# A change to a kernel

A Trainium2 kernel in Tile for eight cores. Each change is traced through the code before it is run; then its result is given, and at the end why.

## The inputs

From the reference program:

~~~python
D_MODEL = 1024
BATCH = 1
SEQ = 512
DEPTH = 2
PLE_DIM = 256
N_MIXERS = 2
N_FOX_LAYERS = (DEPTH + 1) // 2
N_DIL_LAYERS = DEPTH // 2
FOX_HEADS = 16
FOX_HEAD_DIM = D_MODEL // FOX_HEADS
FOX_WIDTH = FOX_HEADS * FOX_HEAD_DIM
FOX_IN = 4 * FOX_WIDTH + FOX_HEADS
QUERY_BLOCK = 128
FORGET_BIAS_CENTER = 2.0
DIL_PATTERN = ((128, 1), (512, 4), (2048, 16))
DIL_GROUPS = len(DIL_PATTERN)
DIL_HEADS_PER_GROUP = 8
DIL_HEAD_DIM = D_MODEL // DIL_HEADS_PER_GROUP
DIL_HEADS = DIL_GROUPS * DIL_HEADS_PER_GROUP
DIL_QKV = DIL_HEADS * DIL_HEAD_DIM
DIL_WIDTH = DIL_HEADS_PER_GROUP * DIL_HEAD_DIM
DIL_IN = 3 * DIL_QKV + DIL_WIDTH
ALIBI_MAX_EXP = 8.0
RMS_EPS = 1e-6
kernel_name = "fox_dilated_hybrid_trunk"
_drawn_inputs = setup_float32
def setup_float32(seed: int = 0) -> dict:
    key = jax.random.key(0)
    ks = jax.random.split(key, 14)
    f32 = jnp.float32
    nrm = lambda k, shape, fan_in: jax.random.normal(k, shape, f32) * fan_in ** -0.5
    return {
        "x": jax.random.normal(ks[0], (BATCH, SEQ, D_MODEL), f32),
        "p": jax.random.normal(ks[1], (DEPTH, BATCH, SEQ, PLE_DIM), f32),
        "fox_norm": 1.0 + 0.02 * jax.random.normal(ks[2], (N_FOX_LAYERS, D_MODEL), f32),
        "fox_w_in": nrm(ks[3], (N_FOX_LAYERS, D_MODEL, FOX_IN), D_MODEL),
        "fox_b_f": FORGET_BIAS_CENTER + 0.5 * jax.random.normal(ks[4], (N_FOX_LAYERS, FOX_HEADS), f32),
        "fox_w_out": nrm(ks[5], (N_FOX_LAYERS, FOX_WIDTH, D_MODEL), FOX_WIDTH),
        "dil_norm": 1.0 + 0.02 * jax.random.normal(ks[6], (N_DIL_LAYERS, D_MODEL), f32),
        "dil_w_in": nrm(ks[7], (N_DIL_LAYERS, D_MODEL, DIL_IN), D_MODEL),
        "dil_w_out": nrm(ks[8], (N_DIL_LAYERS, DIL_WIDTH, D_MODEL), DIL_WIDTH),
        "ple_w_up": nrm(ks[9], (DEPTH, PLE_DIM, D_MODEL), PLE_DIM),
        "ple_w_gate": nrm(ks[10], (DEPTH, D_MODEL, D_MODEL), D_MODEL),
        "final_norm": 1.0 + 0.02 * jax.random.normal(ks[11], (D_MODEL,), f32),
    }
def setup_float32(seed=0):
    import zlib
    import numpy as np
    out = dict(_drawn_inputs(seed))
    spreads = {}
    factors = {'fox_norm': 7.237, 'dil_norm': 8.0, 'final_norm': 2.831}
    for name, (base, spread) in spreads.items():
        noise = np.random.default_rng([zlib.crc32(name.encode()), seed]).standard_normal(out[name].shape)
        drawn = base * np.exp(spread * noise) if base else spread * noise
        out[name] = __import__('jax').numpy.asarray(drawn.astype(out[name].dtype))
    for name, factor in factors.items():
        out[name] = (out[name] * factor).astype(out[name].dtype)
    return out
def setup_inputs():
    return {k: jnp.asarray(v).astype(jnp.bfloat16) for k, v in setup_float32(0).items()}
~~~

## The kernel

This version passes the check below.

~~~python
import numpy as np
import ml_dtypes
from concourse import mybir
import concourse.bass as bass
BF = mybir.dt.bfloat16
HF = mybir.dt.float16
F32 = mybir.dt.float32
ACT = mybir.ActivationFunctionType
OP = mybir.AluOpType
ET = mybir.EngineType
GROUPS = [list(range(8))]
EPS = 1e-6
NEG = -1e30
def input_shard_spec():
    return {}
def _dil_bias():
    slopes = 2.0 ** (-8.0 * np.arange(1, 25, dtype=np.float64) / 24.0)
    i = np.arange(128)[:, None]
    j = np.arange(128)[None, :]
    tab = np.zeros((8, 128, 9, 128), np.float32)
    for c in range(8):
        for b in range(7):
            d = 4 * (i - j) + 3 - b
            tab[c, :, b] = np.where((d >= 0) & (d <= 128), -slopes[c] * d, NEG)
        d = 4 * (i - j)
        tab[c, :, 7] = np.where(d >= 0, -slopes[8 + c] * d, NEG)
        tab[c, :, 8] = np.where((d >= 0) & (d % 16 == 0), -slopes[16 + c] * d, NEG)
    return tab.reshape(8 * 128, 9 * 128)
def kernel(tc, ins, outs):
    nc = tc.nc
    out = outs[0]
    eye = np.eye(128, dtype=np.float32)
    tri = np.triu(np.ones((128, 128), np.float32))
    causal = np.where(tri.T > 0, 0.0, NEG)
    cst_b = nc.inline_tensor(np.concatenate([eye, causal, tri], axis=1).astype(ml_dtypes.bfloat16), name="cst_b")
    sel = np.zeros((6, 2, 128), np.float32)
    sel[0:3, 0] = 1.0
    sel[3:6, 1] = 1.0
    cst_s = nc.inline_tensor(sel.reshape(6, 256).astype(ml_dtypes.bfloat16), name="cst_s")
    dil_tab = nc.inline_tensor(_dil_bias(), name="dil_tab")
    def after(dma, gate):
        if gate is not None:
            tc.add_manual_dep(dma.ins, gate.ins.name, mybir.DependencyInfo(mybir.DependencyClass.Sync, mybir.DependencyReason.DATA), reason="keep the DMA queues free for the exchange")
        return dma
    with (
        tc.sbuf_pool(name="sb", bufs=1) as sb,
        tc.sbuf_pool(name="wk", bufs=2) as wk,
        tc.psum_pool(name="pp", bufs=8) as pp,
        tc.manual_schedule(engines={ET.SP, ET.PE, ET.Activation, ET.DVE, ET.Pool}),
    ):
        def bank(shape, dt, name):
            return pp.tile(shape, dt, name=name, tag="bank")
        x = sb.tile([128, 4, 1024], BF, name="x", tag="x")
        xsrc = ins["x"][0].rearrange("(t p) c -> t p c", p=128)
        cb = sb.tile([128, 384], BF, name="cb")
        gl = sb.tile([8, 128], BF, name="gl")
        nc.scalar.dma_start(out=x[:, 0, :], in_=xsrc[0])
        nc.scalar.dma_start(out=cb[:], in_=cst_b[:, :])
        identb, maskb = cb[:, 0:128], cb[:, 128:256]
        nc.scalar.dma_start(out=gl[:], in_=ins["fox_norm"][0].rearrange("(k p) -> k p", p=128))
        pid = nc.sync.partition_id()
        res, half = pid // 2, (pid % 2) * 64
        fsrc = ins["fox_w_in"][0, :, 0:4096].rearrange("(kt p) (s c) -> p kt s c", p=128, c=1024)
        fsrc2 = ins["fox_w_in"][0].rearrange("(kt p) c -> p kt c", p=128)
        wf = [sb.tile([128, 8, 128], BF, name=f"wf{s}") for s in range(4)]
        wff = sb.tile([128, 8, 2], BF, name="wff")
        def load_wf(s):
            nc.sync.dma_start(out=wf[s][:], in_=fsrc[:, :, s, bass.ds(pid * 128, 128)])
        selb = sb.tile([6, 2, 128], BF, name="selb")
        nc.scalar.dma_start(out=selb[:], in_=cst_s[:, :].rearrange("p (h c) -> p h c", h=2))
        load_wf(1)
        for t in range(1, 4):
            nc.sync.dma_start(out=x[:, t, :], in_=xsrc[t])
        nc.sync.dma_start(out=wff[:], in_=fsrc2[:, :, bass.ds(pid * 2 + 4096, 2)])
        bfb = sb.tile([128, 2], BF, name="bfb")
        nc.sync.dma_start(out=bfb[:], in_=ins["fox_b_f"][0:1, bass.ds(pid * 2, 2)].to_broadcast([128, 2]))
        load_wf(0)
        load_wf(2)
        load_wf(3)
        xs = sb.tile([64, 1024], BF, name="xs")
        psh = [sb.tile([64, 256], BF, name=f"psh{i}") for i in range(2)]
        wo, wg, wu = [], [], []
        def load_layer(i, w_out):
            nc.sync.dma_start(out=psh[i][:], in_=ins["p"][i, 0].rearrange("(i r) c -> i r c", r=4)[bass.ds(half, 64), bass.ds(res, 1), :])
            u = sb.tile([128, 2, 1024], BF, name=f"wu{i}", tag="wu")
            nc.sync.dma_start(out=u[:], in_=ins["ple_w_up"][i].rearrange("(kt p) c -> p kt c", p=128))
            a = sb.tile([128, 8, 1024], BF, name=f"wo{i}", tag="wo")
            asrc = w_out[0].rearrange("(kt p) c -> p kt c", p=128)
            g = sb.tile([128, 8, 1024], BF, name=f"wg{i}", tag="wg")
            gsrc = ins["ple_w_gate"][i].rearrange("(kt p) c -> p kt c", p=128)
            for d, s in ((a, asrc), (g, gsrc)):
                for q in range(4):
                    nc.sync.dma_start(out=d[:, 2 * q:2 * q + 2, :], in_=s[:, 2 * q:2 * q + 2, :])
            wo.append(a), wg.append(g), wu.append(u)
        nc.sync.dma_start(out=xs[:], in_=ins["x"][0].rearrange("(i r) c -> i r c", r=4)[bass.ds(half, 64), bass.ds(res, 1), :])
        load_layer(0, ins["fox_w_out"])
        gd = sb.tile([16, 128], BF, name="gd")
        nc.sync.dma_start(out=gd[0:8, :], in_=ins["dil_norm"][0].rearrange("(k p) -> k p", p=128))
        nc.sync.dma_start(out=gd[8:16, :], in_=ins["final_norm"][:].rearrange("(k p) -> k p", p=128))
        mhalf = sb.tile([128, 4], F32, name="mhalf")
        nc.gpsimd.memset(mhalf[:], -0.5)
        onesb = sb.tile([128, 512], BF, name="onesb")
        nc.vector.memset(onesb[:], 1.0)
        warm = sb.tile([128, 1], F32, name="warm")
        nc.scalar.activation(warm[:], mhalf[:, 0:1], ACT.Exp)
        onesf = sb.tile([128, 128], F32, name="onesf")
        nc.gpsimd.memset(onesf[:], 1.0)
        epsf = sb.tile([1, 64], F32, name="epsf")
        nc.gpsimd.memset(epsf[:], 1024 * EPS)
        v_sb = sb.tile([128, 4, 2, 65], HF, name="v_sb")
        nc.gpsimd.memset(v_sb[:, :, :, 64:65], 1.0)
        vd = sb.tile([128, 4, 3, 129], HF, name="vd")
        nc.gpsimd.memset(vd[:, :, :, 128:129], 2.0)
        identf = sb.tile([128, 128], F32, name="identf")
        nc.gpsimd.tensor_copy(identf[:], identb)
        identh = sb.tile([128, 128], HF, name="identh")
        nc.gpsimd.tensor_copy(identh[:], identb)
        trif = sb.tile([128, 128], F32, name="trif")
        nc.gpsimd.tensor_copy(trif[:], cb[:, 256:384])
        def spin(n):
            scr = bank([128, 512], F32, "spin")
            for _ in range(n):
                nc.tensor.matmul(scr[:], lhsT=onesb[:, 0:128], rhs=onesb[:], start=True, stop=True, skip_group_check=True)
        spin(5)
        gp = bank([128, 8], BF, "gps")
        nc.tensor.transpose(gp[:], gl[:], identb[0:8, 0:8])
        gfox32 = sb.tile([128, 8], F32, name="gfox32")
        nc.vector.tensor_copy(gfox32[:], gp[:])
        gsc = sb.tile([128, 8], F32, name="gsc")
        gda = sb.tile([128, 8], F32, name="gda")
        ghi = sb.tile([128, 8], F32, name="ghi")
        glo = sb.tile([128, 8], F32, name="glo")
        nc.vector.tensor_scalar(gsc[:], gfox32[:], 2097153.0, None, OP.mult)
        nc.vector.tensor_tensor(gda[:], gsc[:], gfox32[:], OP.subtract)
        nc.vector.tensor_tensor(ghi[:], gsc[:], gda[:], OP.subtract)
        nc.vector.tensor_tensor(glo[:], gfox32[:], ghi[:], OP.subtract)
        whi = [sb.tile([128, 8, 128], HF, name=f"whi{s}", tag=f"hT{s}") for s in range(2)]
        wlo = [sb.tile([128, 8, 128], HF, name=f"wlo{s}", tag=f"hT{2+s}") for s in range(2)]
        def g_on_pool(dst, src, g, k0, k1):
            nc.gpsimd.tensor_tensor(dst[:, k0:k1], src[:, k0:k1], g[:, k0:k1].unsqueeze(2).to_broadcast([128, k1 - k0, 128]), OP.mult)
        ss = sb.tile([128, 5], F32, name="ss")
        rstd = sb.tile([128, 4], F32, name="rstd")
        msq = sb.tile([128, 4], F32, name="msq")
        hrstd = sb.tile([128, 4], F32, name="hrstd")
        xT = sb.tile([128, 8, 512], BF, name="xT", tag="xT")
        def xtrans(t, j0=0, j1=8):
            tp = bank([128, j1 - j0, 128], BF, "tp")
            for j in range(j0, j1):
                nc.tensor.transpose(tp[:, j - j0, :], x[:, t, 128 * j:128 * j + 128], identb)
            return tp
        kps = bank([128, 512], F32, "kps")
        def kmm(t):
            ts = slice(t * 128, (t + 1) * 128)
            for part in range(2):
                for kt in range(8):
                    nc.tensor.matmul(kps[:, ts], lhsT=(whi, wlo)[part][1][:, kt, :], rhs=xT[:, kt, ts],
                                     start=t == 0 and kt == 0 and part == 0, stop=kt == 7 and part == 1, skip_group_check=True)
        def junk():
            return wk.tile([128, 1024], BF, name="junk", tag="sm", bufs=4)
        tp0 = xtrans(0)
        nc.scalar.activation(junk()[:], x[:, 0, :], ACT.Square, accum_out=ss[:, 0:1])
        nc.vector.tensor_copy(xT[:, :, 0:128], tp0[:])
        g_on_pool(wlo[1], wf[1], glo, 0, 8)
        for kt in range(8):
            nc.vector.tensor_scalar(whi[1][:, kt, :], wf[1][:, kt, :], ghi[:, kt:kt + 1], None, OP.mult)
        tp1 = xtrans(1)
        nc.scalar.activation(junk()[:], x[:, 1, :], ACT.Square, accum_out=ss[:, 1:2])
        nc.vector.tensor_copy(xT[:, :, 128:256], tp1[:])
        kmm(0)
        tp2 = xtrans(2)
        nc.scalar.activation(junk()[:], x[:, 2, :], ACT.Square, accum_out=ss[:, 2:3])
        nc.vector.tensor_copy(xT[:, :, 256:384], tp2[:])
        kmm(1)
        tp3 = [xtrans(3, 0, 4), xtrans(3, 4, 8)]
        nc.scalar.activation(junk()[:, 0:512], x[:, 3, 0:512], ACT.Square, accum_out=ss[:, 3:4])
        nc.vector.tensor_tensor_reduce(junk()[:, 0:512], x[:, 3, 512:1024], x[:, 3, 512:1024], 1.0, 0.0, OP.mult, OP.add, ss[:, 4:5])
        nc.scalar.copy(xT[:, 0:4, 384:512], tp3[0][:])
        nc.vector.tensor_copy(xT[:, 4:8, 384:512], tp3[1][:])
        nc.vector.tensor_tensor(ss[:, 3:4], ss[:, 3:4], ss[:, 4:5], OP.add)
        nc.vector.tensor_scalar(msq[:], ss[:, 0:4], 1.0 / 1024, EPS, OP.mult, OP.add)
        wfh = sb.tile([128, 8, 2], HF, name="wfh")
        nc.gpsimd.tensor_tensor(wfh[:], wff[:], gfox32[:].unsqueeze(2).to_broadcast([128, 8, 2]), OP.mult)
        nc.gpsimd.tensor_tensor(rstd[:], msq[:], mhalf[:], OP.pow)
        fps = bank([128, 4, 2], F32, "fps")
        kmm(2)
        for t in range(4):
            for kt in range(8):
                nc.tensor.matmul(fps[:, t, :], lhsT=xT[:, kt, t * 128:(t + 1) * 128], rhs=wfh[:, kt, :],
                                 start=t == 0 and kt == 0, stop=kt == 7, skip_group_check=True)
        kmm(3)
        for kt in range(8):
            nc.vector.tensor_scalar(whi[0][:, kt, :], wf[0][:, kt, :], ghi[:, kt:kt + 1], None, OP.mult)
        for kt in range(5):
            nc.scalar.activation(wlo[0][:, kt, :], wf[0][:, kt, :], ACT.Copy, scale=glo[:, kt:kt + 1])
        g_on_pool(wlo[0], wf[0], glo, 5, 8)
        wv = [sb.tile([128, 8, 128], HF, name=f"wvz{s}") for s in range(2)]
        for s in range(2):
            g_on_pool(wv[s], wf[2 + s], gfox32, 0, 8)
        y = sb.tile([128, 4, 2], F32, name="y")
        nc.vector.tensor_tensor(y[:], fps[:], rstd[:].unsqueeze(2).to_broadcast([128, 4, 2]), OP.mult)
        nc.vector.tensor_tensor(y[:], y[:], bfb[:].unsqueeze(1).to_broadcast([128, 4, 2]), OP.add)
        mn = sb.tile([128, 8], F32, name="mn")
        yf = y[:].rearrange("p t h -> p (t h)")
        nc.vector.scalar_tensor_tensor(mn[:], yf, -1.0, yf, OP.mult, OP.min)
        ee = sb.tile([128, 8], F32, name="ee")
        nc.scalar.activation(ee[:], mn[:], ACT.Exp)
        ll = sb.tile([128, 8], F32, name="ll")
        nc.scalar.activation(ll[:], ee[:], ACT.Ln, bias=1.0)
        nc.scalar.activation(warm[:], ll[:, 0:1], ACT.Exp, scale=-1.0)
        lf = sb.tile([128, 4, 2], F32, name="lf")
        pre = sb.tile([128, 2, 2], F32, name="pre")
        qps = bank([128, 512], F32, "qps")
        def qmm(part, k0, k1):
            for kt in range(k0, k1):
                nc.tensor.matmul(qps[:], lhsT=(whi, wlo)[part][0][:, kt, :], rhs=xT[:, kt, :], start=kt == 0 and part == 0, stop=kt == 7 and part == 1)
        r3 = sb.tile([128, 4, 3], BF, name="r3")
        rr = sb.tile([128, 4], F32, name="rr")
        nc.vector.tensor_copy(r3[:, :, 0], rstd[:])
        nc.vector.tensor_tensor(rr[:], rstd[:], r3[:, :, 0], OP.subtract)
        nc.vector.tensor_copy(r3[:, :, 1], rr[:])
        nc.vector.tensor_tensor(r3[:, :, 2], rr[:], r3[:, :, 1], OP.subtract)
        nc.vector.tensor_scalar(hrstd[:], rstd[:], 0.5, None, OP.mult)
        qmm(0, 0, 4)
        rtp = bank([3, 512], BF, "rtp")
        for t in range(4):
            nc.tensor.transpose(rtp[:, t * 128:(t + 1) * 128], r3[:, t, :], identb)
        rT = sb.tile([3, 512], BF, name="rT")
        nc.vector.tensor_copy(rT[:], rtp[:])
        nc.vector.scalar_tensor_tensor(lf[:].rearrange("p t h -> p (t h)"), yf, 0.0, ll[:], OP.min, OP.subtract)
        nc.vector.tensor_tensor(pre[:, 0], lf[:, 0], lf[:, 1], OP.add)
        nc.vector.tensor_tensor(pre[:, 1], pre[:, 0], lf[:, 2], OP.add)
        qmm(0, 4, 8)
        rb_ps = bank([128, 512], F32, "rb")
        nc.tensor.matmul(rb_ps[:], lhsT=onesb[0:3, 0:128], rhs=rT[:], start=True, stop=True)
        cps = bank([128, 4, 2], F32, "cps")
        nc.tensor.matmul(cps[:].rearrange("p t h -> p (t h)"), lhsT=trif[:], rhs=lf[:].rearrange("p t h -> p (t h)"), start=True, stop=False, skip_group_check=True)
        nc.tensor.matmul(cps[:, 1, :], lhsT=onesf[:], rhs=lf[:, 0, :], start=False, stop=True, skip_group_check=True)
        nc.tensor.matmul(cps[:, 2:4, :].rearrange("p t h -> p (t h)"), lhsT=onesf[:], rhs=pre[:].rearrange("p t h -> p (t h)"), start=False, stop=True, skip_group_check=True)
        rbc = sb.tile([128, 512], F32, name="rbc")
        nc.vector.tensor_copy(rbc[:], rb_ps[:])
        c3 = sb.tile([128, 4, 2, 3], BF, name="c3")
        cr = sb.tile([128, 4, 2], F32, name="cr")
        nc.vector.tensor_scalar(c3[:, :, :, 0], cps[:], -1.0, None, OP.mult)
        nc.vector.scalar_tensor_tensor(cr[:], cps[:], -1.0, c3[:, :, :, 0], OP.mult, OP.subtract)
        nc.vector.tensor_copy(c3[:, :, :, 1], cr[:])
        nc.vector.tensor_tensor(c3[:, :, :, 2], cr[:], c3[:, :, :, 1], OP.subtract)
        kf = sb.tile([128, 512], F32, name="kf")
        nc.vector.tensor_tensor(kf[:], kps[:], rbc[:], OP.mult)
        qmm(1, 0, 4)
        ctp = bank([6, 512], BF, "ctp")
        for t in range(4):
            nc.tensor.transpose(ctp[:, t * 128:(t + 1) * 128], c3[:, t].rearrange("p h k -> p (h k)"), identb)
        cT = sb.tile([6, 512], BF, name="cT")
        nc.scalar.copy(cT[:], ctp[:])
        qmm(1, 4, 8)
        qf = sb.tile([128, 512], F32, name="qf")
        nc.vector.scalar_tensor_tensor(qf[:], qps[:], 0.125, rbc[:], OP.mult, OP.mult)
        ncb = sb.tile([128, 2, 512], F32, name="ncb", tag="ncb")
        for h in range(2):
            cp = bank([128, 512], F32, "np_")
            nc.tensor.matmul(cp[:], lhsT=selb[:, h, :], rhs=cT[:], start=True, stop=True)
            if h == 0:
                nc.vector.tensor_copy(ncb[:, h, :], cp[:])
            else:
                nc.scalar.copy(ncb[:, h, :], cp[:])
        sz = sb.tile([128, 4, 128], F32, name="sz")
        gated = sb.tile([128, 4, 128], HF, name="gated")
        gT = sb.tile([128, 512], HF, name="gT")
        prs, pTs, sps, vps, ops_ = {}, {}, {}, {}, {}
        def vz(t):
            vp = bank([128, 2, 128], F32, "vp")
            for s in range(2):
                for kt in range(8):
                    nc.tensor.matmul(vp[:, s, :], lhsT=xT[:, kt, t * 128:(t + 1) * 128], rhs=wv[s][:, kt, :], start=s == 0 and kt == 0, stop=kt == 7, skip_group_check=True)
            vps[t] = vp
        def vz_out(t):
            vp = vps[t]
            nc.scalar.activation(v_sb[:, t, :, 0:64], vp[:, 0, :].rearrange("p (h d) -> p h d", h=2), ACT.Copy, scale=rstd[:, t:t + 1])
            nc.scalar.activation(sz[:, t, :], vp[:, 1, :], ACT.Tanh, scale=hrstd[:, t:t + 1])
        def vz_gate(t):
            nc.vector.scalar_tensor_tensor(sz[:, t, :], sz[:, t, :], 1.0, vps[t][:, 1, :], OP.add, OP.mult)
            nc.gpsimd.tensor_scalar(sz[:, t, :], sz[:, t, :], hrstd[:, t:t + 1], None, OP.mult)
        def scores(t):
            n = 128 * (t + 1)
            sp = [bank([128, 512], F32, "sp") for _ in range(2)]
            for h in range(2):
                hs = slice(64 * h, 64 * h + 64)
                nc.tensor.matmul(sp[h][:, 0:n], lhsT=qf[hs, t * 128:(t + 1) * 128], rhs=kf[hs, 0:n], start=True, stop=False)
            for h in range(2):
                nc.tensor.matmul(sp[h][:, n - 128:n], lhsT=identb, rhs=maskb, start=False, stop=True)
            sps[t] = sp
        def softmax(t):
            n = 128 * (t + 1)
            for h in range(2):
                sm = wk.tile([128, 512], F32, name="sm", tag="sm", bufs=4)
                mx = wk.tile([128, 1], F32, name="mx", bufs=4)
                nc.vector.tensor_tensor_reduce(sm[:, 0:n], sps[t][h][:, 0:n], ncb[:, h, 0:n], -1.0, 3e38, OP.add, OP.min, mx[:])
                pr = wk.tile([128, 512], HF, name="pr", tag="pr", bufs=8)
                nc.scalar.activation(pr[:, 0:n], sm[:, 0:n], ACT.Exp, bias=mx[:], scale=-1.0)
                prs[t, h] = pr
        def ptrans(t, act=False):
            n = 128 * (t + 1)
            pT = wk.tile([128, 2, 512], HF, name="pT", tag="pT", bufs=4)
            for h in range(2):
                tp = bank([128, 512], HF, "tph")
                for b in range(t + 1):
                    nc.tensor.transpose(tp[:, b * 128:(b + 1) * 128], prs[t, h][:, b * 128:(b + 1) * 128], identh[:])
                (nc.scalar.copy if act and h else nc.vector.tensor_copy)(pT[:, h, 0:n], tp[:, 0:n])
            pTs[t] = pT
        def pv(t):
            op = bank([128, 2, 65], F32, "op")
            for h in range(2):
                for b in range(t + 1):
                    nc.tensor.matmul(op[:, h, :], lhsT=pTs[t][:, h, b * 128:(b + 1) * 128], rhs=v_sb[:, b, h, :], start=h == 0 and b == 0, stop=b == t, skip_group_check=True)
            ops_[t] = op
        def gate_o(t):
            op = ops_[t]
            rd = wk.tile([128, 2], F32, name="rd")
            nc.vector.reciprocal(rd[:], op[:, :, 64])
            for h in range(2):
                nc.vector.scalar_tensor_tensor(gated[:, t, 64 * h:64 * h + 64], op[:, h, 0:64], rd[:, h:h + 1], sz[:, t, 64 * h:64 * h + 64], OP.mult, OP.mult)
        def gtrans(t):
            tp = bank([128, 128], HF, "tg")
            nc.tensor.transpose(tp[:], gated[:, t, :], identh[:])
            nc.scalar.copy(gT[:].rearrange("p (r i) -> p r i", r=4)[:, :, 32 * t:32 * t + 32], tp[:].rearrange("p (i r) -> p r i", r=4))
        def tail_pre(i, residual):
            hp = [bank([128, 4, 64], F32, "hp") for _ in range(2)]
            residual(hp)
            tp = bank([128, 2, 64], BF, "tpl")
            for kk in range(2):
                nc.tensor.transpose(tp[:, kk, :], psh[i][:, kk * 128:(kk + 1) * 128], identb[0:64, 0:64])
            if i == 0:
                spin(1)
            pT = sb.tile([128, 2, 64], BF, name=f"plT{i}")
            nc.vector.tensor_copy(pT[:], tp[:])
            up = bank([128, 8, 64], F32, "up")
            for j in range(8):
                for kk in range(2):
                    nc.tensor.matmul(up[:, j, :], lhsT=wu[i][:, kk, 128 * j:128 * j + 128], rhs=pT[:, kk, :], start=j == 0 and kk == 0, stop=kk == 1, skip_group_check=True)
            ups = sb.tile([128, 8, 64], F32, name="ups")
            nc.vector.tensor_scalar(ups[:], up[:], 0.5, None, OP.mult)
            return hp, ups
        def tail_post(i, ga, hp, ups):
            h1b = sb.tile([128, 8, 64], BF, name="h1b")
            gps = [bank([128, 4, 64], F32, "gp") for _ in range(2)]
            def gmm(kh):
                for jo in range(8):
                    for k in range(4 * kh, 4 * kh + 4):
                        nc.tensor.matmul(gps[jo // 4][:, jo % 4, :], lhsT=wg[i][:, k, 128 * jo:128 * jo + 128], rhs=h1b[:, k, :], start=k == 0 and jo % 4 == 0, stop=k == 7, skip_group_check=True)
            for j in range(8):
                for kt in range(8):
                    nc.tensor.matmul(hp[j // 4][:, j % 4, :], lhsT=wo[i][:, kt, 128 * j:128 * j + 128], rhs=ga[:, kt, :], start=False, stop=kt == 7, skip_group_check=True)
                if j == 3:
                    nc.scalar.copy(h1b[:, 0:4, :], hp[0][:])
            nc.vector.tensor_copy(h1b[:, 4:8, :], hp[1][:])
            gmm(0)
            gmm(1)
            th = sb.tile([128, 8, 64], F32, name="th")
            h2 = sb.tile([128, 8, 64], F32, name=f"h2_{i}")
            sq = sb.tile([128, 8, 64], BF, name="sq")
            hg = sb.tile([128, 8, 64], F32 if i == 0 else BF, name=f"hg{i}")
            sp = bank([64, 1], F32, "ssq")
            nc.tensor.matmul(sp[:], lhsT=epsf[:], rhs=onesf[0:1, 0:1], start=True, stop=False)
            q0, q1 = slice(0, 4), slice(4, 8)
            nc.scalar.activation(th[:, q0], gps[0][:], ACT.Tanh, scale=0.5)
            nc.scalar.activation(th[:, q1], gps[1][:], ACT.Tanh, scale=0.5)
            nc.vector.scalar_tensor_tensor(th[:, q0], th[:, q0], 1.0, ups[:, q0], OP.add, OP.mult)
            nc.vector.scalar_tensor_tensor(th[:, q1], th[:, q1], 1.0, ups[:, q1], OP.add, OP.mult)
            nc.vector.tensor_tensor(h2[:, q0], th[:, q0], hp[0][:], OP.add)
            nc.vector.tensor_tensor(h2[:, q1], th[:, q1], hp[1][:], OP.add)
            nc.scalar.activation(sq[:, q0], h2[:, q0], ACT.Square)
            nc.scalar.activation(sq[:, q1], h2[:, q1], ACT.Square)
            spin(3)
            for q in range(2):
                for j in range(4 * q, 4 * q + 4):
                    nc.tensor.matmul(sp[:], lhsT=sq[:, j, :], rhs=onesb[:, 0:1], start=False, stop=j == 7)
            for q in range(2):
                js = slice(4 * q, 4 * q + 4)
                nc.vector.tensor_tensor(hg[:, js], h2[:, js], g32[:, i, js].unsqueeze(2).to_broadcast([128, 4, 64]), OP.mult)
            rs = sb.tile([64, 1], F32, name="rs")
            ms = sb.tile([64, 1], F32, name="ms")
            nc.scalar.copy(ms[:], sp[:])
            nc.gpsimd.tensor_tensor(rs[:], ms[:], mhalf[0:64, 0:1], OP.pow)
            if i == 1:
                hrow = sb.tile([64, 8, 128], BF, name="hrow")
                tps = [bank([64, 4, 128], BF, "tpo") for _ in range(2)]
                for j in range(8):
                    nc.tensor.transpose(tps[j // 4][:, j % 4, :], hg[:, j, :], identb)
                nc.vector.tensor_scalar(hrow[:, 0:4], tps[0][:], rs[:], None, OP.mult)
                nc.scalar.activation(hrow[:, 4:8], tps[1][:], ACT.Copy, scale=rs[:])
                return None, hrow
            rp = bank([128, 64], F32, "rp")
            spin(2)
            nc.tensor.matmul(rp[:], lhsT=rs[:].to_broadcast([64, 128]), rhs=identf[0:64, 0:64], start=True, stop=True)
            spin(4)
            hn = sb.tile([128, 8, 64], HF, name="hn")
            n = 4
            for q in range(n):
                js = slice(8 // n * q, 8 // n * (q + 1))
                nc.vector.tensor_tensor(hn[:, js], hg[:, js], rp[:].unsqueeze(1).to_broadcast([128, 8 // n, 64]), OP.mult)
            return h2, hn
        def a2a(src, name):
            ga = sb.tile([128, 8, 64], HF, name=name)
            with tc.collective(replica_groups=GROUPS, shared_outs=[ga[:]], sems=1) as cc:
                (recv,) = cc.sems
                inc = cc.remote_dma_broadcast_einops(ga[:], src[:].rearrange("p (s f) -> p s f", s=8), remote_sem=recv, rearrange="R p S f -> S p R f")
                cc.wait_inc(recv, inc, acquire=[ga[:]])
            return ga
        def res0(hp):
            for j in range(8):
                nc.tensor.matmul(hp[j // 4][:, j % 4, :], lhsT=xs[:, 128 * j:128 * j + 128], rhs=identb[0:64, 0:64], start=j % 4 == 0, stop=False, skip_group_check=True)
        g32 = sb.tile([128, 2, 8], F32, name="g32")
        scores(3)
        softmax(3)
        scores(0)
        softmax(0)
        vz(0)
        vz_out(0)
        scores(1)
        softmax(1)
        vz_gate(0)
        vz(1)
        vz_out(1)
        scores(2)
        softmax(2)
        vz_gate(1)
        ptrans(0)
        ptrans(3)
        vz(2)
        vz_out(2)
        ptrans(1)
        pv(0)
        vz_gate(2)
        gate_o(0)
        vz(3)
        vz_out(3)
        pv(1)
        ptrans(2, True)
        gate_o(1)
        vz_gate(3)
        gtrans(0)
        pv(3)
        gate_o(3)
        pv(2)
        gtrans(1)
        gate_o(2)
        spin(2)
        gtrans(3)
        spin(1)
        gtrans(2)
        gdp = bank([128, 16], BF, "gdp")
        nc.tensor.transpose(gdp[:], gd[:], identb[0:16, 0:16])
        nc.scalar.activation(g32[:].rearrange("p a b -> p (a b)"), gdp[:], ACT.Copy, scale=32.0)
        ga = a2a(gT, "ga0")
        mark = sb.tile([128, 1], F32, name="mark")
        gate = nc.gpsimd.memset(mark[:], 0.0)
        hp, ups = tail_pre(0, res0)
        wd = sb.tile([128, 10, 8, 128], BF, name="wd")
        dsrc = ins["dil_w_in"][0].rearrange("(kt p) (s c) -> p kt s c", p=128, c=1024)
        def load_wd(s, gate):
            after(nc.sync.dma_start(out=wd[:, s], in_=dsrc[:, :, s, bass.ds(pid * 128, 128)]), gate)
        for n, s in enumerate((0, 3, 1, 4, 2, 5)):
            load_wd(s, gate if n == 0 else None)
        hT = [sb.tile([128, 8, 2, 64], HF, name=f"hT{q}", tag=f"hT{q}") for q in range(4)]
        with tc.collective(replica_groups=GROUPS, shared_outs=[h[:].rearrange("p r a b -> p r (a b)") for h in hT], sems=4) as cc:
            h2, hn = tail_post(0, ga, hp, ups)
            for q in range(4):
                dst = hT[q][:].rearrange("p r a b -> p r (a b)")
                inc = cc.remote_dma_broadcast_einops(dst, hn[:, 2 * q:2 * q + 2, :].rearrange("p a b -> p (a b)"), remote_sem=cc.sems[q], repeat="R p f -> S p R f")
            for q in range(4):
                dst = hT[q][:].rearrange("p r a b -> p r (a b)")
                cc.wait_inc(cc.sems[q], inc, acquire=[dst])
        qd = sb.tile([128, 3, 4, 128], HF, name="qd")
        kd = sb.tile([128, 3, 4, 128], HF, name="kd")
        qkp = [bank([128, 8, 64], F32, "qkp") for _ in range(6)]
        gate = None
        for q in range(4):
            for s in (0, 3, 1, 4, 2, 5):
                for jj in range(2):
                    mm = nc.tensor.matmul(qkp[s][:], lhsT=wd[:, s, 2 * q + jj, :], rhs=hT[q][:, :, jj, :], start=q == 0 and jj == 0, stop=q == 3 and jj == 1)
                    gate = gate or mm
        for n, s in enumerate((6, 7, 8, 9)):
            load_wd(s, gate if n == 0 else None)
        bm = sb.tile([128, 1152], F32, name="bm", tag="ncb")
        nc.sync.dma_start(out=bm[:], in_=dil_tab[bass.ds(pid * 128, 128), :])
        load_layer(1, ins["dil_w_out"])
        for s in (0, 3, 1, 4, 2, 5):
            src = qkp[s][:].rearrange("p (r h) i -> p r (h i)", h=2)
            if s < 3:
                nc.scalar.activation(qd[:, s], src, ACT.Copy, scale=float(128.0 ** -0.5))
            else:
                nc.vector.tensor_copy(kd[:, s - 3], src)
        szd = sb.tile([128, 4, 128], F32, name="szd")
        gatd = sb.tile([128, 4, 128], HF, name="gatd")
        gTd = sb.tile([128, 512], HF, name="gTd")
        dpr, dpT, dvps, dst_, dops = {}, {}, {}, {}, {}
        def dvz(r):
            vp = bank([128, 512], F32, "dvp")
            for k in range(8):
                for h in range(2):
                    nc.tensor.matmul(vp[64 * h:64 * h + 64, :], lhsT=hT[k // 2][:, 2 * r + h, k % 2, :], rhs=wd[:, 6:10, k, :],
                                     start=k == 0, stop=k == 7, skip_group_check=True)
            dvps[r] = vp
        def dvz_out(r):
            vp = dvps[r]
            nc.scalar.copy(vd[:, r, :, 0:128], vp[:, 0:384].rearrange("p (g d) -> p g d", g=3))
            nc.scalar.activation(szd[:, r, :], vp[:, 384:512], ACT.Tanh, scale=0.5)
        def dvz_gate(r):
            nc.vector.scalar_tensor_tensor(szd[:, r, :], szd[:, r, :], 1.0, dvps[r][:, 384:512], OP.add, OP.mult)
        def dscore(r):
            sa = bank([128, 512], F32, "sa")
            nc.tensor.matmul(sa[:], lhsT=qd[:, 0, r, :], rhs=kd[:, 0].rearrange("p r i -> p (r i)"), start=True, stop=True)
            sc = bank([128, 2, 128], F32, "sc")
            for g in (1, 2):
                nc.tensor.matmul(sc[:, g - 1, :], lhsT=qd[:, g, r, :], rhs=kd[:, g, r, :], start=g == 1, stop=True, skip_group_check=True)
            dst_[r] = (sa, sc, wk.tile([128, 768], F32, name="smd", tag="sm", bufs=4), wk.tile([128, 1], F32, name="ma", bufs=4), wk.tile([128, 1], F32, name="mxd", bufs=4))
        def dmax(*rs_):
            for r in rs_:
                sa, sc, sm, ma, mx = dst_[r]
                nc.vector.tensor_tensor_reduce(sm[:, 0:512], sa[:], bm[:, (3 - r) * 128:(7 - r) * 128], -1.0, 3e38, OP.add, OP.min, ma[:])
            for r in rs_:
                sa, sc, sm, ma, mx = dst_[r]
                nc.vector.tensor_tensor_reduce(sm[:, 512:768], sc[:].rearrange("p a b -> p (a b)"), bm[:, 896:1152], -1.0, ma[:], OP.add, OP.min, mx[:])
        def dexp(r):
            sa, sc, sm, ma, mx = dst_[r]
            pr = wk.tile([128, 768], HF, name="prd", tag="pr", bufs=8)
            nc.scalar.activation(pr[:], sm[:], ACT.Exp, bias=mx[:], scale=-1.0)
            dpr[r] = pr
        def dtrans(r, on_act=False):
            tp = bank([128, 6, 128], HF, "tpd")
            for b in range(6):
                nc.tensor.transpose(tp[:, b, :], dpr[r][:, b * 128:(b + 1) * 128], identh[:])
            pT = wk.tile([128, 6, 128], HF, name="pTd", tag="pT", bufs=4)
            (nc.scalar.copy if on_act else nc.vector.tensor_copy)(pT[:], tp[:])
            dpT[r] = pT
        def dpv(r):
            op = bank([128, 129], F32, "opd")
            for b in range(6):
                rhs = vd[:, b, 0, :] if b < 4 else vd[:, r, b - 3, :]
                nc.tensor.matmul(op[:], lhsT=dpT[r][:, b, :], rhs=rhs, start=b == 0, stop=b == 5)
            dops[r] = op
        def dgate(r):
            op = dops[r]
            rd = wk.tile([128, 1], F32, name="rdd")
            nc.vector.reciprocal(rd[:], op[:, 128:129])
            nc.vector.scalar_tensor_tensor(gatd[:, r, :], op[:, 0:128], rd[:], szd[:, r, :], OP.mult, OP.mult)
        def dgt(r):
            tp = bank([128, 128], HF, "tgd")
            nc.tensor.transpose(tp[:], gatd[:, r, :], identh[:])
            nc.scalar.copy(gTd[:, r * 128:(r + 1) * 128], tp[:])
        def res1(hp):
            for q in range(2):
                nc.tensor.matmul(hp[q][:].rearrange("p a b -> p (a b)"), lhsT=identf[:], rhs=h2[:, 4 * q:4 * q + 4].rearrange("p a b -> p (a b)"), start=True, stop=False, skip_group_check=True)
        dvz(0)
        dvz_out(0)
        dvz_gate(0)
        dscore(0)
        dscore(1)
        dmax(0, 1)
        dvz(1)
        dexp(0)
        dexp(1)
        dvz_out(1)
        dvz_gate(1)
        dscore(2)
        dscore(3)
        dmax(2, 3)
        dvz(2)
        dvz_out(2)
        dtrans(0)
        dtrans(1)
        dvz_gate(2)
        dexp(2)
        dexp(3)
        dvz(3)
        dvz_out(3)
        dtrans(2)
        dvz_gate(3)
        dtrans(3, True)
        dpv(0)
        dgate(0)
        dpv(1)
        dgate(1)
        dpv(2)
        dgate(2)
        dgt(0)
        dpv(3)
        dgate(3)
        dgt(1)
        dgt(2)
        dgt(3)
        ga = a2a(gTd, "ga1")
        hp, ups = tail_pre(1, res1)
        fin = sb.tile([64, 8, 1024], BF, name="fin", tag="x")
        with tc.collective(replica_groups=GROUPS, shared_outs=[fin[:]], sems=1) as cc:
            _, hrow = tail_post(1, ga, hp, ups)
            (recv,) = cc.sems
            inc = cc.remote_dma_broadcast_einops(fin[:], hrow[:].rearrange("p a b -> p (a b)"), remote_sem=recv, repeat="R p f -> S p R f")
            cc.wait_inc(recv, inc, acquire=[fin[:]])
        ov = out[0].rearrange("(b i r) c -> i r b c", b=2, r=4)
        for r in range(4):
            (nc.sync if r % 2 == 0 else nc.scalar).dma_start(out=ov[:, r], in_=fin[:, 2 * r:2 * r + 2, :])
~~~

## The check

Each version is built for the chip and then run in the instruction-level simulator with its race detector on. The run must end, and the outputs must be finite and agree with the reference within bounds. A version can fail by a data race, a semaphore race, a deadlock, NaN or inf, wrong values, a read of memory that it has not written, or a refusal by the build. The simulator fills memory that was never written with NaN and refuses most reads of bytes that still belong to an earlier tile. Tile gives a tile its slot at its first write; tiles of one tag take their slots in the order in which the code first writes them, while other ready work may be reordered; a deadlock over slots is found when the kernel is built. The race detector takes semaphore waits and drains, with what follows from them, as order. Queue order serves between TensorE's matmuls and transposes, except in the row-tile case below; on another engine it does not order a compute instruction's write after an earlier compute instruction's read, whatever the distance. It also counts as data races, when nothing orders them, two engines on one PSUM bank and 32-partition quadrant, reads included; two matmuls from different row tiles of one tiling mode into one bank and quadrant; and two Pool instructions in which different Q7 cores both read or both write the same 16 partitions, the cores being counted from each operand's start partition. A wait on an engine's compute instruction covers its earlier compute instructions. Most reads of SBUF or PSUM bytes last written under another tensor's name are refused, padding included.

## Change 1, to the kernel above

~~~diff
--- before.py
+++ after.py
@@ -2,6 +2,8 @@
 import ml_dtypes
 from concourse import mybir
 import concourse.bass as bass
+from concourse.libnrt import PhysicalAddress
+from concourse.replica_groups import get_dma_mask_from_physical, logical_to_physical_core_id
 BF = mybir.dt.bfloat16
 HF = mybir.dt.float16
 F32 = mybir.dt.float32
@@ -329,8 +331,6 @@
             tp = bank([128, 2, 64], BF, "tpl")
             for kk in range(2):
                 nc.tensor.transpose(tp[:, kk, :], psh[i][:, kk * 128:(kk + 1) * 128], identb[0:64, 0:64])
-            if i == 0:
-                spin(1)
             pT = sb.tile([128, 2, 64], BF, name=f"plT{i}")
             nc.vector.tensor_copy(pT[:], tp[:])
             up = bank([128, 8, 64], F32, "up")
@@ -436,25 +436,23 @@
         vz_out(3)
         pv(1)
         ptrans(2, True)
+        vz_gate(3)
         gate_o(1)
-        vz_gate(3)
         gtrans(0)
         pv(3)
         gate_o(3)
         pv(2)
         gtrans(1)
         gate_o(2)
-        spin(2)
-        gtrans(3)
-        spin(1)
-        gtrans(2)
         gdp = bank([128, 16], BF, "gdp")
         nc.tensor.transpose(gdp[:], gd[:], identb[0:16, 0:16])
+        hp, ups = tail_pre(0, res0)
+        gtrans(3)
+        gtrans(2)
         nc.scalar.activation(g32[:].rearrange("p a b -> p (a b)"), gdp[:], ACT.Copy, scale=32.0)
         ga = a2a(gT, "ga0")
         mark = sb.tile([128, 1], F32, name="mark")
         gate = nc.gpsimd.memset(mark[:], 0.0)
-        hp, ups = tail_pre(0, res0)
         wd = sb.tile([128, 10, 8, 128], BF, name="wd")
         dsrc = ins["dil_w_in"][0].rearrange("(kt p) (s c) -> p kt s c", p=128, c=1024)
         def load_wd(s, gate):
@@ -595,8 +593,15 @@
         with tc.collective(replica_groups=GROUPS, shared_outs=[fin[:]], sems=1) as cc:
             _, hrow = tail_post(1, ga, hp, ups)
             (recv,) = cc.sems
-            inc = cc.remote_dma_broadcast_einops(fin[:], hrow[:].rearrange("p a b -> p (a b)"), remote_sem=recv, repeat="R p f -> S p R f")
-            cc.wait_inc(recv, inc, acquire=[fin[:]])
+            src = hrow[:].rearrange("p a b -> p (a b)")
+            for arm in tc.SwitchCoreId([ET.Pool]):
+                rank = arm.logical % 8
+                ends = [logical_to_physical_core_id(arm.logical - rank + r, arm.node_id_4) for r in range(8)]
+                masks = [get_dma_mask_from_physical(p, ends[0]) for p in ends]
+                to = PhysicalAddress.from_phys(ends[0], node_id=arm.node_id_4)
+                cc.remote_dma(fin[:, rank, :], src, remote_sem=recv, pid=to.pnc, routing_id=to.rid, dma_engine_mask=masks[rank])
+                if rank == 0:
+                    cc.wait_inc(recv, sum(bin(m).count("1") for m in masks), acquire=[fin[:]])
         ov = out[0].rearrange("(b i r) c -> i r b c", b=2, r=4)
         for r in range(4):
             (nc.sync if r % 2 == 0 else nc.scalar).dma_start(out=ov[:, r], in_=fin[:, 2 * r:2 * r + 2, :])
~~~

### Trace

1. The diff, hunk by hunk.
   - Imports: `PhysicalAddress`, `get_dma_mask_from_physical`, `logical_to_physical_core_id`.
   - `tail_pre`: the `spin(1)` for `i == 0` goes, with one `"bank"` slot.
   - Schedule: `vz_gate(3)` moves ahead of `gate_o(1)`. `spin(2)` and `spin(1)` go. The `gdp` transpose and `tail_pre(0, res0)` now come before `gtrans(3)` and `gtrans(2)`, and so before `a2a(gT, "ga0")`.
   - End: the broadcast of `hrow` into every core's `fin` becomes one `cc.remote_dma` per core, addressed to `ends[0]`. `cc.wait_inc` is issued only in an arm with `rank == 0`. The four output DMAs are unchanged.

2. Removed spins. Each wrote a scratch bank that nobody reads, from `onesb`. Only TensorE work disappears. No other instruction took its order from these matmuls, since their only consumer was the slot release. Closed.

3. `vz_gate(3)` before `gate_o(1)`. DVE order is now the copy of `ptrans(2, True)` for h=0, then `vz_gate(3)`, then `gate_o(1)`. `vz_gate(3)` needs `vps[3]` and the Tanh of `vz_out(3)`, which ACT runs before its h=1 copy of `ptrans(2, True)`. Both sources come earlier on PE and ACT. `gate_o(1)` reads `ops_[1]` from `pv(1)` and `sz[:, 1, :]`, finished by Pool after `vz_gate(1)`. Different t indices of `sz` are touched. Could the later release of op1 block PE? The next PE allocations are `tg` and the op of `pv(3)`; whichever slot they take, DVE reaches `gate_o(1)` without needing them. No cycle.

4. `tail_pre(0)` moved: names. `res0` is defined ahead of the call, reads `xs`, and `identb` comes from `cb`. `psh[0]` and `wu[0]` are loaded in `load_layer(0, ...)`. `onesb` is not needed there. `hp` and `ups` keep their names until `tail_post(0, ga, hp, ups)`. `g32` is allocated before `scores(3)` and written by the activation, still ahead of `tail_post`. All writers precede.

5. `tail_pre(0)` moved: banks. The first-write order is op(3), op(2), tg(1), gdp, hp, hp, tpl, up, tg(3), tg(2), then gp, gp, ssq, spin.
   - Held long are the two hp banks and gdp. gdp is released by the ACT activation after the copy of `gtrans(2)`. At tg(2) the unreleased banks can be gdp, two hp, tpl, up, tg(3), plus op(2): seven, and tg(2) makes eight. Every temporary one of them has a reader already queued on DVE or ACT with its PE source issued earlier.
   - In `tail_post`, suppose slots rotated strictly: hp, hp, tpl, up, tg, tg, gp, gp would fill eight and ssq would ask for the first hp. That bank is released by the `h1b` copy and the `h2` addition, the second of which needs `gmm(0)` and `gmm(1)`; PE issues those before the `ssq` matmul. So even then no deadlock. With any free slot it is easier.

6. `hp` accumulation group. `start=j % 4 == 0` is set for j=0 in hp[0] and j=4 in hp[1]; the other columns overwrite because their bits were cleared. The gtrans transposes now fall between the residual and the `wo` matmuls, but in their own banks. The Trainium skill's PSUM page says that a `first_mm` clears bits over its own 2 KiB bank and written quadrants only, so the open hp groups survive. The values are unchanged.

7. Does `gT` reach the exchange complete? `gtrans(0)`, `gtrans(1)`, `gtrans(3)`, `gtrans(2)` all write `gT` through ACT before `a2a(gT, "ga0")`. With r=4 and 32 columns per t, all 512 columns are written. Closed by the four calls.

8. The final exchange: destination. `fin[:, rank, :]` is `[64, 1024]`; `src` is `hrow` flattened, 8·128 = 1024 columns on 64 partitions, both BF. The shapes agree. For rank 0: `ends[0]` is itself, row 0. For rank 3: row 3 of core 0. For rank 7: row 7 of core 0. After the eight sends, core 0 has rows 0 to 7, and the order R is as before.

9. Semaphore count on core 0: `sum(bin(m).count("1") for m in masks)` adds one per engine in each sender's mask. Each sender r uses `masks[rank]`, i.e. `masks[r]`, so the terms match the senders under an increment of one per masked engine. Whether `remote_dma` increments exactly so is not printed. Cores 1 to 7 receive nothing on `recv` and wait for nothing, which is consistent.

10. What do cores 1 to 7 hold in `fin`? Question: is there another writer of `fin` on these cores? The only write is `cc.remote_dma(fin[:, rank, :], src, ..., pid=to.pnc, ...)`, with `to` built from `ends[0]` in every arm. For core 1: its send lands in core 0's row 1, and its own `fin` gets no byte. The same holds for cores 2 through 7. Formerly `remote_dma_broadcast_einops(..., repeat="R p f -> S p R f")` filled all eight.

11. Are the reads guarded? The closing loop, `for r in range(4): ... dma_start(out=ov[:, r], in_=fin[:, 2 * r:2 * r + 2, :])`, is outside the `SwitchCoreId` arms and has no test on `rank`. It runs on every core. On core 1, r=0 reads `fin[:, 0:2, :]`, bytes 0 to 4095 of each of 64 partitions.

12. What lies there? `fin` has `tag="x"` with bufs=1, so it takes the slot of `x`. `x` is `[128, 4, 1024]` BF, 8192 bytes per partition; `fin` is 8·1024·2 = 16384 bytes. Bytes 0 to 8191 were last written by the DMAs into `x`, under another name: r=0 and r=1 read them. Bytes 8192 to 16383 were never written on cores 1 to 7: r=2 and r=3 read those. Neither `shared_outs=[fin[:]]` nor the `acquire` in the rank 0 arm stores data there. The check refuses most reads of bytes last written under another tensor's name.

13. Ordering: on those cores no writer competes with the read of `fin`, so no race comes first. `hrow` stays in its own slot to the end. Whether the builder accepts the arms with a wait in only some of them is not shown; nothing printed forbids it.

14. Weighing: the reshuffled schedule holds. The certain fault is the ungated read of `fin` on seven cores, met on every schedule at the output DMAs, before any comparison. The unwritten second half would rank second. The forecast is a refused read of stale or unwritten memory; the remaining doubt is whether the run checks cores other than 0.

Verdict before the run: it reads memory that it has not written, or goes out of bounds (chance of passing: 14 in 100).

### Result

The version read memory that it had not written, or went out of bounds.

~~~text
concourse.bass_interp.WorkerFailure: Worker process crashed during simulation: 2 (exit code 1), 3 (exit code 1), 5 (exit code 1), 6 (exit code 1), 7 (exit code 1), 8 (exit code 1)
Worker 2 raised RuntimeError: Attempt to read data for sbuf tensor fin_1280 (id: 160) accessed memory that's potentially conflicting with
- x_105 (line 55, id: 6)
(The other workers' errors are in this exception's `raised`, and on stderr.)
~~~

## Why change 1 failed

Another version passed the same check. Against the failing version:

~~~diff
--- before.py
+++ after.py
@@ -488,6 +488,8 @@
                 nc.scalar.activation(qd[:, s], src, ACT.Copy, scale=float(128.0 ** -0.5))
             else:
                 nc.vector.tensor_copy(kd[:, s - 3], src)
+        fin = sb.tile([64, 8, 1024], BF, name="fin", tag="x")
+        nc.gpsimd.memset(fin[:], 0.0)
         szd = sb.tile([128, 4, 128], F32, name="szd")
         gatd = sb.tile([128, 4, 128], HF, name="gatd")
         gTd = sb.tile([128, 512], HF, name="gTd")
@@ -589,7 +591,6 @@
         dgt(3)
         ga = a2a(gTd, "ga1")
         hp, ups = tail_pre(1, res1)
-        fin = sb.tile([64, 8, 1024], BF, name="fin", tag="x")
         with tc.collective(replica_groups=GROUPS, shared_outs=[fin[:]], sems=1) as cc:
             _, hrow = tail_post(1, ga, hp, ups)
             (recv,) = cc.sems
~~~

The fault is a read of `fin` on cores that nobody fills. Every arm builds `to` from `ends[0]`, so all eight `cc.remote_dma(fin[:, rank, :], ...)` land in core 0's `fin`. The output loop stands after the arms and runs on every core.

Elsewhere `fin` still holds its slot's previous contents. With `tag="x"` it follows `x`, whose 4·1024·2 = 8192 bytes per partition are the first half of `fin`'s 8·1024·2 = 16384. The first read, `fin[:, 0:2, :]`, takes bytes 0 to 4095, last written as `x`. The message names that pair, `fin_1280` and `x_105`. The deciding rule is the check's: most reads of bytes last written under another tensor's name are refused, this one among them. In the first kernel `repeat="R p f -> S p R f"` filled every core's `fin`.

The repair allocates `fin` earlier, and `nc.gpsimd.memset(fin[:], 0.0)` writes all 16384 bytes under its own name. It removes the uninitialised read but delivers no result: cores 1 to 7 then store zeros. Since that version passed, their values cannot decide the comparison.

A chip keeps no tensor names, by the code: core 0's rows would still arrive, and the others would store leftover bytes where the repair stores zeros. For core 0's answer only the checker objects.

The trace in hindsight. Steps 10 to 12 decided it, and the pair named there is the one in the message.

Step 9 is false in "wait for nothing" for cores 1 to 7: the output DMAs come after the join, so they wait for the largest count over the arms, and the join pads the other arms up to it. There is no hang, and the padding brings no data.

Step 9's one increment per masked engine was a guess; the passing version keeps that count.

Step 5 lists the wrong banks at `tg(2)`. The `up` matmuls before it need `pT`, which DVE copies from `tpl` after `gate_o(2)`, so `tpl` and op(2) have been read by then; tg(0) and tg(1), which wait for ACT, can still be held. The total is still eight, and the passing version keeps this schedule.

Step 14's doubt is settled: reads on other cores are checked. Six workers are listed against the seven cores forecast; why one is missing is not shown.

Step 12's second fault, the unwritten bytes 8192 to 16383, is absent from the passing version, whose memset covers them.

To carry over. When a broadcast to all cores becomes a send to one core, check every later read of the destination buffer that all cores still execute, and what its slot held before. An announced wait count puts no data there.
